# A change to a kernel

A Trainium2 kernel in Tile. Each change is traced through the code before it is run; then its result is given, and at the end why.

## The inputs

From the reference program:

~~~python
D_MODEL = 1024
BATCH = 1
SEQ = 1024
DEPTH = 1
DEC_BATCH = 8
DEC_SEQ = 16
PAST_LEN = 1024
CHUNK = 64
Q_BLOCK = 128
HG_HEADS = 4
HG_DK = 128
HG_DV = 128
MLA_HEADS = 4
MLA_NOPE = 128
MLA_ROPE = 64
MLA_V = 128
Q_LORA = 384
KV_LORA = 256
ROPE_THETA = 10000.0
MLA_SCALE = (MLA_NOPE + MLA_ROPE) ** -0.5
MIX_WIDTH = HG_HEADS * HG_DV + MLA_HEADS * MLA_V
IN_WIDTH = 2 * HG_HEADS * HG_DK + 2 * HG_HEADS * HG_DV + Q_LORA + KV_LORA + MLA_ROPE
D_FF = 2816
CONV_W = 3
EPS = 1e-6
kernel_name = 'hymba_hgrn2_mla_convglu_adaln_stream_step'
_drawn_inputs = setup_inputs
def setup_inputs(seed: int = 0) -> dict:
    key = jax.random.key(seed)
    ks = jax.random.split(key, 26)
    D = D_MODEL
    L = DEPTH
    def nrm(k, shape, scale):
        return jax.random.normal(k, shape, jnp.float32) * scale
    return {
        'x_prompt': nrm(ks[0], (BATCH, SEQ, D), 1.0),
        'x_sample': nrm(ks[1], (DEC_BATCH, DEC_SEQ, D), 1.0),
        'c_prompt': nrm(ks[2], (BATCH, D), 1.0),
        'c_sample': nrm(ks[3], (DEC_BATCH, D), 1.0),
        'cache_kv_latent': nrm(ks[4], (L, DEC_BATCH, PAST_LEN, KV_LORA), 1.0),
        'cache_k_rope': nrm(ks[5], (L, DEC_BATCH, PAST_LEN, MLA_ROPE), 1.0),
        'state_hgrn': nrm(ks[6], (L, DEC_BATCH, HG_HEADS, HG_DK, HG_DV), 0.5),
        'state_ffn_conv': nrm(ks[7], (L, DEC_BATCH, CONV_W - 1, D_FF), 1.0),
        'w_ada': nrm(ks[8], (L, D, 6 * D), 0.5 * D ** -0.5),
        'b_ada': nrm(ks[9], (L, 6 * D), 0.01),
        'norm_mix_gain': 1.0 + nrm(ks[10], (L, D), 0.02),
        'w_in': nrm(ks[11], (L, D, IN_WIDTH), D ** -0.5),
        'hg_lb_logits': nrm(ks[12], (L + 1, HG_HEADS * HG_DK), 0.1),
        'hg_norm_gain': 1.0 + nrm(ks[13], (L, HG_DV), 0.02),
        'mla_q_norm_gain': 1.0 + nrm(ks[14], (L, Q_LORA), 0.02),
        'mla_kv_norm_gain': 1.0 + nrm(ks[15], (L, KV_LORA), 0.02),
        'w_uq': nrm(ks[16], (L, Q_LORA, MLA_HEADS * (MLA_NOPE + MLA_ROPE)), Q_LORA ** -0.5),
        'w_uk': nrm(ks[17], (L, KV_LORA, MLA_HEADS, MLA_NOPE), KV_LORA ** -0.5),
        'w_uv': nrm(ks[18], (L, KV_LORA, MLA_HEADS, MLA_V), KV_LORA ** -0.5),
        'w_out': nrm(ks[19], (L, MIX_WIDTH, D), MIX_WIDTH ** -0.5),
        'norm_ffn_gain': 1.0 + nrm(ks[20], (L, D), 0.02),
        'w_up': nrm(ks[21], (L, D, 2 * D_FF), D ** -0.5),
        'conv_w': nrm(ks[22], (L, CONV_W, D_FF), CONV_W ** -0.5),
        'conv_b': nrm(ks[23], (L, D_FF), 0.01),
        'w_down': nrm(ks[24], (L, D_FF, D), D_FF ** -0.5),
        'final_norm_gain': 1.0 + nrm(ks[25], (D,), 0.02),
    }
def setup_inputs(seed=0):
    import zlib
    import numpy as np
    out = dict(_drawn_inputs(seed))
    spreads = {}
    factors = {'cache_kv_latent': 5.074,
     'cache_k_rope': 8.0,
     'norm_mix_gain': 2.996,
     'hg_norm_gain': 8.0,
     'mla_q_norm_gain': 8.0,
     'mla_kv_norm_gain': 3.011,
     'w_uq': 2.827,
     'w_uk': 3.138,
     'norm_ffn_gain': 8.876,
     'conv_b': 37.322,
     'final_norm_gain': 7.757}
    for name, (base, spread) in spreads.items():
        noise = np.random.default_rng([zlib.crc32(name.encode()), seed]).standard_normal(out[name].shape)
        drawn = base * np.exp(spread * noise) if base else spread * noise
        out[name] = __import__('jax').numpy.asarray(drawn.astype(out[name].dtype))
    for name, factor in factors.items():
        out[name] = (out[name] * factor).astype(out[name].dtype)
    return out
~~~

## The kernel

This version passes the check below. Parts that the changes do not touch are left out, as marked.

~~~python
import math
from contextlib import ExitStack
import numpy as np
import concourse.bacc as bacc
import concourse.bass as bass
import concourse.tile as tile
from concourse import mybir
from concourse.bass_utils import run_bass_kernel_spmd
F32 = mybir.dt.float32
F32R = mybir.dt.float32r
U8 = mybir.dt.uint8
AF = mybir.ActivationFunctionType
ALU = mybir.AluOpType
AX = mybir.AxisListType
P = 128
DM = 1024
SEQ = 1024
NB = 8
DS = 16
NSMP = NB * DS
T = SEQ + NSMP
PAST = 1024
HH = 4
QL = 384
KVL = 256
ROPE = 64
DFF = 2816
NFF = DFF // P
EPS = 1e-6
SCALE = (128 + 64) ** -0.5
HSCALE = 128 ** -0.5
KT = DM // P
TG = 384
NTG = 3
NT = T // P
EXT = 2 + SEQ + NB * (DS + 2)
CV = EXT - 2
NEG = -3.0e38
SH1, SC1, G1, SH2, SC2, G2 = range(6)
ADA_BLOCKS = (
# ... lines 41 to 45 left out
V_BADA = 0
V_GMIX = 48
V_GFFN = 56
V_GFIN = 64
V_QG = 72
V_KVG = 75
V_HGG = 77
V_LB = 78
V_CW = 86
V_CB = 152
NV = 174
LEVELS = (0, 1, 2, 4, 8, 16)
def _masks():
# ... lines 59 to 61 left out
    for i, h in enumerate(LEVELS):
        if h == 0:
            ok = s[:, None] == t[None, :]
        else:
            ok = (
                (s[:, None] // (2 * h) == t[None, :] // (2 * h))
# ... lines 68 to 70 left out
        m[:, i] = ok
    return m
def _rope_tables():
    half = ROPE // 2
    inv = (10000.0 ** (-np.arange(half) / half)).astype(np.float32)
    pos = np.concatenate([np.arange(SEQ), np.tile(PAST + np.arange(DS), NB)]).astype(np.float32)
    ang = (pos[None, :] * inv[:, None]).astype(np.float32)
    cos = np.cos(ang.astype(np.float64)).astype(np.float32)
    sin = np.sin(ang.astype(np.float64)).astype(np.float32)
    return np.tile(cos, (4, 1)), np.concatenate([-sin, sin, -sin, sin], 0)
def layout(i):
# ... lines 82 to 95 left out
    def unit(a):
        return a.reshape(a.shape[0] // P, P, a.shape[1]).transpose(1, 0, 2)
    def cols(a, o, n=P):
        return unit(a[:, o:o + n])
    kp = w[:, 2688:2752]
    r["w_in"] = c(np.stack(
        [cols(w, o + P * h) for h in range(HH) for o in (512, 1536, 0)]
        + [cols(w, 2048 + P * j) for j in range(5)]
        + [unit(np.concatenate([kp, kp], 1))]
    ))
    r["w_hi"] = c(np.stack([cols(w, 1024 + 256 * p, 256) for p in range(2)]))
# ... lines 107 to 110 left out
    ))
    r["w_uk"] = c(unit(g["w_uk"][0].reshape(KVL, HH * P)))
    r["w_uv"] = c(unit(g["w_uv"][0].reshape(KVL, HH * P)))
    r["w_ukT"] = c(g["w_uk"][0].transpose(2, 1, 0))
    lat = g["cache_kv_latent"][0]
    r["lat"] = c(lat.reshape(NB, 8, P, KVL).transpose(0, 2, 1, 3))
# ... lines 117 to 119 left out
    r["st_c"] = c(g["state_ffn_conv"][0].reshape(NB, 2, NFF, P).transpose(3, 2, 0, 1))
    wo = g["w_out"][0]
    r["w_out"] = c(np.stack([cols(wo, P * d) for d in range(KT)]))
    wu = g["w_up"][0]
    r["w_up"] = c(np.stack([np.stack([cols(wu, P * j), cols(wu, DFF + P * j)]) for j in range(NFF)]))
    r["w_down"] = c(g["w_down"][0].reshape(NFF, P, DM))
    def ch(a):
        return a.reshape(-1, P).T
    r["vecs"] = c(np.concatenate([
        ch(g["b_ada"][0]), ch(g["norm_mix_gain"][0]), ch(g["norm_ffn_gain"][0]),
# ... lines 130 to 139 left out
    co, si = _rope_tables()
    r["rope"] = c(np.stack([co, si]))
    return r
OUTS = {
    "y": (KT, P, T),
# ... lines 145 to 150 left out
def unlayout(o):
# ... lines 152 to 155 left out
    c = np.ascontiguousarray
    return (
        c(y[:SEQ]).reshape(1, SEQ, DM),
        c(y[SEQ:]).reshape(NB, DS, DM),
# ... lines 160 to 168 left out
class Layer:
    def __init__(self, tc, I, O, ctx):
        self.tc, self.nc, self.I, self.O = tc, tc.nc, I, O
        e = ctx.enter_context
        self.cp = e(tc.tile_pool(name="cp", bufs=1))
        self.wp = e(tc.tile_pool(name="wp", bufs=1))
        self.up = e(tc.tile_pool(name="up", bufs=1))
        self.pp = e(tc.tile_pool(name="pp", bufs=1, space=bass.MemoryType.PSUM))
        self.dp = e(tc.tile_pool(name="dp", bufs=1, space=bass.MemoryType.DRAM))
        self.n = 0
        self.lab = "k"
        self.bg, self.slow = [], []
    def name(self, s):
        self.n += 1
        import sys
        f = sys._getframe(2).f_code.co_name
        return f"{f}_{s}{self.n}"
    def u(self, shape=(P, T), dt=F32, s="u"):
        return self.up.tile(list(shape), dt, tag="u", bufs=24, name=self.name(s))
    def b(self, shape=(P, T), dt=F32, s="b"):
        return self.up.tile(list(shape), dt, tag="b", bufs=12, name=self.name(s))
    def s(self, shape, dt=F32):
        return self.up.tile(list(shape), dt, tag="s", bufs=5, name=self.name("s"))
    def t(self, n=1, k="t"):
        return self.up.tile([P, n], F32, tag="t", bufs=12, name=self.name(k))
    def ps(self, tag="mm"):
        return self.pp.tile([P, 512], F32, tag=tag, bufs=4, name=self.name(tag))
    def const(self, shape, dt=F32):
        return self.cp.tile(list(shape), dt, name=self.name("c"))
    def step(self, n):
        for _ in range(n):
            self.advance(self.bg)
        for _ in range(2):
            self.advance(self.slow)
    def advance(self, gens):
        for g in list(gens):
            if next(g, self) is self:
                gens.remove(g)
    def drain(self, gens=None):
        while gens or (gens is None and self.bg):
            self.advance(gens or self.bg)
    def wload(self, src, shape, eng=None):
        nc = self.nc
        raw, hi, lo = self.w(shape), self.w(shape, F32R), self.w(shape, F32R)
        nc.sync.dma_start(raw, src)
        nc.scalar.copy(hi, raw)
        (eng or nc.gpsimd).tensor_sub(lo, raw, hi.bitcast(F32))
        return hi, lo
    def w(self, shape, dt=F32):
        return self.wp.tile(list(shape), dt, tag="w", bufs=7, name=self.name("w"))
    def split(self, hi, lo, raw):
        self.nc.scalar.copy(hi, raw)
        self.nc.vector.tensor_sub(lo, raw, hi.bitcast(F32))
    def mm3(self, out, w, x, start, stop):
        mm = self.nc.tensor.matmul
        mm(out, lhsT=w[0], rhs=x[0], start=start, stop=False)
        mm(out, lhsT=w[0], rhs=x[1], start=False, stop=False)
        mm(out, lhsT=w[1], rhs=x[0], start=False, stop=stop)
    def rstd(self, r, v, l):
        nc = self.nc
        nc.scalar.activation(l, v, AF.Ln)
        nc.scalar.activation(r, l, AF.Exp, scale=-0.5)
        nc.vector.tensor_mul(l, r, r)
        nc.vector.scalar_tensor_tensor(l, v, -0.5, l, op0=ALU.mult, op1=ALU.mult)
        nc.vector.scalar_tensor_tensor(r, l, 1.5, r, op0=ALU.add, op1=ALU.mult)
    def ms(self, v, sq, n, tag="bg"):
        nc = self.nc
        w = sq.shape[-1]
        for o in range(0, w, 512):
            m = min(512, w - o)
            p = self.ps(tag)
            nc.tensor.matmul(p[:, :m], lhsT=self.ones, rhs=sq[:, o:o + m], start=True, stop=True)
            nc.vector.tensor_scalar(v[:, o:o + m], p[:, :m], 1.0 / n, EPS, op0=ALU.mult, op1=ALU.add)
    def explog(self):
        self.tc.keep_in_program_order(self.nc.scalar.preload_act_table_set("natural_log_exp_and_others"))
    def constants(self):
        nc, I = self.nc, self.I
# ... lines 246 to 252 left out
        ct = self.s([P, KT, 32])
        nc.sync.dma_start(ct, I["c"])
        nc.sync.dma_start(self.vec, I["vecs"])
        nc.sync.dma_start(cst, I["cst"])
        mf = self.s([P, len(LEVELS), 32])
        nc.sync.dma_start(mf, I["msk"])
        nc.vector.tensor_copy(self.msk, mf)
        sg = self.s([P, KT, 32])
# ... lines 261 to 263 left out
        V = self.vec
# ... lines 265 to 278 left out
        nc.vector.tensor_scalar(self.omlb, self.lb, -1.0, 1.0, op0=ALU.mult, op1=ALU.add)
    def ada_load(self, b, new=None):
        w = [(new or self.u)([P, 4, 256], s="wa") for _ in range(2)]
        for i in range(2):
            self.nc.sync.dma_start(w[i], self.I["w_ada"][b, :, 4 * i:4 * i + 4])
        return w
    def ada(self, b, w):
        nc = self.nc
        part = self.ps("bg")
# ... lines 288 to 296 left out
        res = self.ps("bg")
        for j in range(2):
            nc.tensor.matmul(res[:, 9 * j:9 * j + 9], lhsT=sb[:, P * j:P * j + P], rhs=self.sel, start=True, stop=True)
        for j, (m, i) in enumerate(ADA_BLOCKS[b]):
# ... lines 301 to 303 left out
            if m in (SC1, SC2):
                g = (V_GMIX if m == SC1 else V_GFFN) + i
                nc.vector.tensor_scalar(o, r, bias, self.vec[:, g:g + 1], op0=ALU.add, op1=ALU.mult)
            else:
                nc.vector.tensor_scalar_add(o, r, bias)
        yield
    def ada_rest(self):
        for b in range(8, 24):
            w = self.ada_load(b, self.b)
            yield
            yield from self.ada(b, w)
    def smod(self, m, i):
        return self.mod[:, m, i, 1:9].unsqueeze(2).to_broadcast([P, NB, DS])
    def modulate(self, t, kt, sc, sh, lo, hi):
        nc = self.nc
        n = min(hi, SEQ)
        if n > lo:
            nc.scalar.activation(t[:, lo:n], t[:, lo:n], AF.Identity, bias=self.mod[:, sh, kt, 0:1], scale=self.mod[:, sc, kt, 0:1])
        if hi > SEQ:
            v = t[:, SEQ:T].rearrange("p (b t) -> p b t", t=DS)
            nc.vector.tensor_mul(v, v, self.smod(sc, kt))
            nc.vector.tensor_add(v, v, self.smod(sh, kt))
    def front(self):
        nc, I = self.nc, self.I
        self.lab = "fr"
        cs = [slice(TG * g, TG * g + TG) for g in range(NTG)]
        xs = [self.b(s="x") for _ in range(KT)]
        acc, v, r = self.b(), self.b(), self.b()
        def load(g):
            for kt in range(KT):
                nc.sync.dma_start(xs[kt][:, cs[g]], I["x"][kt, :, cs[g]])
        def stats(g):
            for kt in range(KT):
                self.sumsq(acc[:, cs[g]], xs[kt][:, cs[g]], kt == 0, nc.vector)
            self.ms(v[:, cs[g]], acc[:, cs[g]], DM, "mm")
            self.rstd(r[:, cs[g]], v[:, cs[g]], acc[:, cs[g]])
# ... lines 340 to 347 left out
        banks = [self.ps("mm") for _ in range(4)] + [self.ps("bg") for _ in range(2)]
        def prep(kt, g):
            x = xs[kt]
            nc.gpsimd.tensor_mul(x[:, cs[g]], x[:, cs[g]], r[:, cs[g]])
            self.modulate(x, kt, SC1, SH1, TG * g, TG * g + TG)
            self.split(h[kt][0][:, cs[g]], h[kt][1][:, cs[g]], x[:, cs[g]])
        def mult(kt, g):
            for i in range(2):
                self.mm3(banks[3 * i + g][:, :TG], (ws[i][0][:, kt], ws[i][1][:, kt]), (h[kt][0][:, cs[g]], h[kt][1][:, cs[g]]), kt == 0, kt == KT - 1)
# ... lines 357 to 381 left out
        return outs
    def unit(self, j, scale=None, steps=3, new=None):
        nc = self.nc
        w = self.wload(self.I["w_in"][j], [P, KT, P])
# ... lines 386 to 414 left out
    def hgrn(self, hd, hf, hg, hq, v):
        nc, I = self.nc, self.I
# ... lines 417 to 431 left out
        A = self.s([P, NT, 32])
        AF_ = self.b([P, NT, P], s="AF")
        nc.gpsimd.memset(AF_, 0.0)
        for li, h in enumerate(LEVELS + (32,)):
# ... lines 436 to 438 left out
            else:
                X = self.b(s="X")
                def vw(a, i):
                    return a[:, :ns].rearrange("p (n two h) -> p n two h", two=2, h=h)[:, :, i]
# ... lines 443 to 452 left out
                ts = vw(Pa, 1)[:, :, h - 1:h].to_broadcast([P, n, h])
                nc.gpsimd.tensor_add(vw(Sa, 0), vw(Sa, 0), ts)
                nc.vector.tensor_add(vw(Pa, 1), vw(Pa, 1), tf)
                xl = xr = X
            yield
            pb = self.ps("bg")
# ... lines 459 to 473 left out
            if h == 0:
                nc.vector.tensor_mul(A, pv, mb)
            else:
                nc.vector.copy_predicated(A[:, :nt], mb, pv)
            yield
        for c in range(0, P, 32):
            nc.vector.tensor_copy(AF_[c:c + 32, :, c:c + 32], A[c:c + 32])
        X = self.b([P, 8, 2, 64], s="X")
        def half(a, i):
            return a[:, :SEQ].rearrange("p (j c t) -> p j c t", c=2, t=64)[:, :, i]
        nc.scalar.activation(X[:, :, 0], half(Sa, 0), AF.Exp)
        nc.scalar.activation(X[:, :, 1], half(Pa, 1), AF.Exp)
# ... lines 486 to 494 left out
        pb = self.ps("bg")
# ... lines 496 to 498 left out
        yield
        nc.gpsimd.tensor_mul(Sa, Sa, k)
        nc.vector.tensor_mul(hq, hq, Pa)
        kn = self.b([P, NT, P], s="kn")
        for o in range(0, NT, 4):
            m = min(4, NT - o)
            pb = self.ps("bg")
# ... lines 506 to 509 left out
        S = self.b([P, 8, P], s="S")
        for o in range(0, 8, 4):
            pb = self.ps("bg")
            for j in range(o, o + 4):
                nc.tensor.matmul(pb[:, P * (j - o):P * (j - o) + P], lhsT=kn[:, j], rhs=v[:, j], start=True, stop=True)
            for j in range(o, o + 4):
                u = pb[:, P * (j - o):P * (j - o) + P]
                if j == 0:
                    nc.vector.tensor_copy(S[:, 0], u)
                else:
                    nc.vector.scalar_tensor_tensor(S[:, j], S[:, j - 1], Pa[:, P * j + P - 1:P * j + P], u, op0=ALU.mult, op1=ALU.add)
            yield
        nc.scalar.dma_start(self.O["sp_o"][hd], S[:, 7])
        vb = self.b([P, NB, P], s="vb")
        nc.gpsimd.tensor_mul(vb, v[:, 8:9].to_broadcast([P, NB, P]), self.bmask.unsqueeze(2).to_broadcast([P, NB, P]))
        sn = self.b([P, NB, P], s="sn")
        dec = Pa[:, SEQ:].rearrange("p (b t) -> p b t", t=DS)[:, :, DS - 1:DS].to_broadcast([P, NB, P])
        nc.gpsimd.tensor_mul(sn, s0, dec)
        for o in range(0, NB, 4):
            pb = self.ps("bg")
# ... lines 530 to 536 left out
            pb = self.ps("bg")
# ... lines 538 to 551 left out
        vv, r = self.b(s="vv"), self.b(s="r")
        self.ms(vv, sq, P)
        yield
        self.rstd(r, vv, sq)
        nc.gpsimd.tensor_mul(gate, gate, ot)
        nc.vector.tensor_mul(ot, gate, r)
        nc.scalar.dma_start(self.mix[hd], ot)
        yield
    def phase_b(self):
        self.mix = [self.dp.tile([P, T], F32, name=self.name("mix")) for _ in range(8)]
        first = self.front()
        vs = [None] * HH
        for hd in range(HH):
            if hd == 0:
                hf, hg = first
            else:
                hf, hg = self.unit(3 * hd), self.unit(3 * hd + 1)
            hq = self.unit(3 * hd + 2, HSCALE)
            if hd % 2 == 0:
                vs[hd], vs[hd + 1] = self.vpair(hd // 2)
            self.drain()
            self.bg.append(self.hgrn(hd, hf, hg, hq, vs[hd]))
            if hd == 0:
                self.slow.append(self.ada_rest())
    def normed(self, tiles, g, n):
        nc, V = self.nc, self.vec
        acc, sq = self.b(s="acc"), self.b(s="sq")
        nc.scalar.activation(acc, tiles[0], AF.Square)
        for t in tiles[1:]:
            nc.scalar.activation(sq, t, AF.Square)
            nc.vector.tensor_add(acc, acc, sq)
        yield
        v, r = self.b(s="v"), sq
        self.ms(v, acc, n)
        yield
        self.rstd(r, v, acc)
        yield
        for i, t in enumerate(tiles):
            nc.vector.scalar_tensor_tensor(t, t, V[:, g + i:g + i + 1], r, op0=ALU.mult, op1=ALU.mult)
    def rope(self, t):
        nc = self.nc
        q = self.b(s="rq")
        for i in range(4):
            d, e = 32 * i, 32 * (i ^ 1)
            nc.sync.dma_start(q[d:d + 32], t[e:e + 32])
        yield
        nc.gpsimd.tensor_mul(t, t, self.cos)
        nc.vector.tensor_mul(q, q, self.sin)
        nc.vector.tensor_add(t, t, q)
        yield
    def latent_q(self, cq):
        yield from self.normed(cq, V_QG, QL)
        for t in cq:
            hi, lo = self.u(dt=F32R, s="cqh"), self.u(dt=F32R, s="cql")
            self.split(hi, lo, t)
            self.cqs.append((hi, lo))
            yield
    def latent_kv(self, lat):
        nc = self.nc
        yield from self.normed(lat, V_KVG, KVL)
        for j, t in enumerate(lat):
            nc.scalar.dma_start(self.O["lat_o"][j], t)
            hi, lo = self.b([P, SEQ], F32R, s="lh"), self.b([P, SEQ], F32R, s="ll")
            self.split(hi, lo, t[:, :SEQ])
            nc.gpsimd.tensor_copy(self.lat_s[:, j], t[:, SEQ:])
            self.lats.append((hi, lo))
            yield
    def rope_k(self, kp):
        nc = self.nc
        yield from self.rope(kp)
        nc.scalar.dma_start(self.O["kpe_o"], kp[:ROPE])
        self.kph, self.kpl = self.b([P, SEQ], F32R, s="kh"), self.b([P, SEQ], F32R, s="kl")
        self.split(self.kph, self.kpl, kp[:, :SEQ])
        nc.gpsimd.tensor_copy(self.kp_s, kp[:, SEQ:])
        yield
    def rope_q(self, h, rr):
        nc = self.nc
        yield from self.rope(rr)
        a, b = self.u([P, SEQ], F32R, s="qs"), self.u([P, SEQ], F32R, s="qs")
        nc.scalar.copy(a[:64], rr[:64, :SEQ])
        nc.vector.tensor_sub(a[64:], rr[:64, :SEQ], a[:64].bitcast(F32))
        nc.scalar.copy(b[64:], rr[64:, :SEQ])
        nc.vector.tensor_sub(b[:64], rr[64:, :SEQ], b[64:].bitcast(F32))
        self.qs[h], self.qs[h + 1] = a, b
        for j in range(2):
            src = rr[64 * j:64 * j + 64, SEQ:].rearrange("p (b t) -> p b t", t=DS)
            for d in range(2):
                nc.vector.tensor_copy(self.qp_s[64 * d:64 * d + 64, :, h + j], src)
        yield
    def mla_in(self):
        nc, I, V = self.nc, self.I, self.vec
        cq = [self.unit(12 + j, steps=4) for j in range(3)]
        kp = self.unit(17, steps=4)
        self.drain()
        self.smp = self.b([P, 7, P], s="smp")
        self.lat_s, self.kp_s, self.qn_s = self.smp[:, :2], self.smp[:, 2], self.smp[:, 3:]
        self.cqs, self.lats = [], []
        self.cos, self.sin = self.b(s="cos"), self.b(s="sin")
        nc.sync.dma_start(self.cos, I["rope"][0])
        nc.sync.dma_start(self.sin, I["rope"][1])
        self.bg.append(self.latent_q(cq))
        lat = [self.unit(15, steps=2, new=self.b)]
        self.drain()
        self.bg.append(self.rope_k(kp))
        lat.append(self.unit(16, steps=2, new=self.b))
        self.drain()
        self.bg.append(self.latent_kv(lat))
        self.q, self.qs = [None] * HH, [None] * HH
        self.qp_s = self.b([P, NB, HH, DS], s="qps")
        order = (4, 0, 1, 5, 2, 3)
        wq = {}
        for n, u in enumerate(order):
            if n % 2 == 0:
                pr = order[n:n + 2]
                raw, hi, lo = self.w([P, 2, 3, P]), self.w([P, 2, 3, P], F32R), self.w([P, 2, 3, P], F32R)
                for i, j in enumerate(pr):
                    nc.sync.dma_start(raw[:, i], I["w_uq"][:, j])
                self.split(hi, lo, raw)
                for i, j in enumerate(pr):
                    wq[j] = (hi[:, i], lo[:, i])
            w = wq[u]
            if u < 4:
                hi, lo = self.u([P, SEQ], F32R, s="qh"), self.u([P, SEQ], F32R, s="ql")
                self.q[u] = (hi, lo)
            else:
                raw = self.u(s="qr")
            for g in range(NTG):
                c = slice(TG * g, TG * g + TG)
                p = self.ps()
                for k in range(3):
                    self.mm3(p[:, :TG], (w[0][:, k], w[1][:, k]), (self.cqs[k][0][:, c], self.cqs[k][1][:, c]), k == 0, k == 2)
                if u >= 4:
                    nc.scalar.copy(raw[:, c], p[:, :TG])
                else:
                    m = min(TG, SEQ - TG * g)
                    c = slice(TG * g, TG * g + m)
                    nc.scalar.copy(hi[:, c], p[:, :m])
                    nc.vector.tensor_sub(lo[:, c], p[:, :m], hi[:, c].bitcast(F32))
                    if m < TG:
                        nc.scalar.copy(self.qn_s[:, u], p[:, m:TG])
                self.step(1)
            if u >= 4:
                self.bg.append(self.rope_q(2 * (u - 4), raw))
        self.drain()
    def keys(self, pr):
        nc = self.nc
        K = []
        for h in (2 * pr, 2 * pr + 1):
            hi, lo = self.u([P, SEQ], F32R, s="Kh"), self.u([P, SEQ], F32R, s="Kl")
            for o in (0, 512):
                p = self.ps()
                for c in range(2):
                    w = [a[:, c, P * h:P * h + P] for a in self.wuk]
                    self.mm3(p, w, [a[:, o:o + 512] for a in self.lats[c]], c == 0, c == 1)
                nc.scalar.copy(hi[:, o:o + 512], p)
                nc.vector.tensor_sub(lo[:, o:o + 512], p, hi[:, o:o + 512].bitcast(F32))
            K.append((hi, lo))
        V = []
        for q in range(2):
            hi, lo = self.u([P, 4, 256], F32R, s="Vh"), self.u([P, 4, 256], F32R, s="Vl")
            for j in range(4):
                p = self.ps()
                o = 512 * q + P * j
                for c in range(2):
                    w = [a[:, c, 256 * pr:256 * pr + 256] for a in self.wuv]
                    self.mm3(p[:, :256], [a[:, o:o + P] for a in self.lats[c]], w, c == 0, c == 1)
                nc.scalar.copy(hi[:, j], p[:, :256])
                nc.vector.tensor_sub(lo[:, j], p[:, :256], hi[:, j].bitcast(F32))
            V.append((hi, lo))
        return K, V
    def softmax(self, pieces):
        nc = self.nc
        mx = []
        for p, _ in pieces:
            m = self.t()
            nc.vector.tensor_reduce(m, p, axis=AX.X, op=ALU.max)
            mx.append(m)
        m = mx[0]
        for o in mx[1:]:
# ... lines 731 to 733 left out
        for p, d in pieces:
            l = self.t()
            nc.scalar.activation(d, p, AF.Exp, bias=m, accum_out=l)
            ls.append(l)
        l = ls[0]
        for o in ls[1:]:
            nc.vector.tensor_add(l, l, o)
        nc.vector.reciprocal(l, l)
        return l
    def scores(self, h, pj, K):
        nc, mm = self.nc, self.nc.tensor.matmul
# ... lines 745 to 748 left out
        for i in (2 * pj, 2 * pj + 1):
# ... lines 750 to 755 left out
            for b in range(nch):
# ... lines 757 to 762 left out
                mm(p, lhsT=qs[r0:r0 + 64, c], rhs=self.kpl[r0:r0 + 64, k], start=False, stop=True)
                pieces.append((p, pt[:, k]))
            nc.vector.memset(pieces[-1][0][:64, w - 64:], NEG)
            l = self.softmax(pieces)
            nc.vector.tensor_scalar_mul(pt[:, :n], pt[:, :n], l)
            Ps.append(pt)
        return Ps
    def values(self, h, pj, Ps, V):
        nc = self.nc
        po = self.ps("bg")
        nk = 2 * pj + 2
        Ts = []
        for k in range(0, nk, 2):
            pb = self.ps("bg")
            last = k == nk - 2
            w = 384 if last else 512
            nc.tensor.transpose(pb[:, 0:128], Ps[0][:, P * k:P * k + P], self.ident)
            nc.tensor.transpose(pb[:, 128:256], Ps[1][:, P * k:P * k + P], self.ident)
            if not last:
                nc.tensor.transpose(pb[:, 256:384], Ps[0][:, P * k + P:P * k + 256], self.ident)
            nc.tensor.transpose(pb[:, w - 128:w], Ps[1][:, P * k + P:P * k + 256], self.ident)
            t = self.b([P, 2, 512], F32R, s="T")
            nc.scalar.copy(t[:, 0, :w], pb[:, :w])
            nc.vector.tensor_sub(t[:, 1, :w], pb[:, :w], t[:, 0, :w].bitcast(F32))
            Ts.append(t)
        for k in range(nk):
            vv = [a[:, k % 4, P * (h % 2):P * (h % 2) + P] for a in V[k // 4]]
            t = Ts[k // 2]
            if k == nk - 1:
                self.mm3(po[:, 128:256], vv, (t[:, 0, 256:384], t[:, 1, 256:384]), False, True)
            else:
                c = slice(256 * (k % 2), 256 * (k % 2) + 256)
                self.mm3(po[:, :256], vv, (t[:, 0, c], t[:, 1, c]), k == 0, False)
        o = self.s([P, 256])
        nc.scalar.copy(o, po[:, :256])
        nc.scalar.dma_start(self.mix[4 + h][:, 256 * pj:256 * pj + 256], o)
    def sample_mla(self):
        nc, I, mm = self.nc, self.I, self.nc.tensor.matmul
        wk = self.b([P, HH, KVL], s="wkT")
        nc.sync.dma_start(wk, I["w_ukT"])
        ql = self.b([P, 2, NB, HH, DS], s="qlat")
        for c in range(2):
            p = self.ps("bg")
# ... lines 806 to 810 left out
        p = self.ps("bg")
# ... lines 812 to 815 left out
        for pr in range(NB // 2):
            bs = (2 * pr, 2 * pr + 1)
            lT, ln_ = [], []
            kp = self.u([P, PAST], s="kp")
            nc.sync.dma_start(kp, I["kpeT"][pr])
            for b in bs:
                a = [self.u([P, PAST], s="lT") for _ in range(2)]
                for c in range(2):
                    nc.sync.dma_start(a[c], I["latT"][b, :, c])
                lT.append(a)
            for b in bs:
                a = [self.u([P, 4, KVL], s="ln") for _ in range(2)]
                for c in range(2):
                    nc.sync.dma_start(a[c], I["lat"][b, :, 4 * c:4 * c + 4])
                ln_.append(a)
            pt = self.b([P, T], s="Ps")
            nc.gpsimd.memset(pt[:, PAST:], 0.0)
            def score(d, o, w):
                for j, b in enumerate(bs):
                    r = slice(64 * j, 64 * j + 64)
                    if o < PAST:
                        sl = slice(o, o + w)
                        k = [lT[j][c][:, sl] for c in range(2)] + [kp[r, sl]]
                    else:
                        sl = slice(DS * b, DS * b + DS)
                        k = [self.lat_s[:, c, sl] for c in range(2)] + [self.kp_s[r, sl]]
                    for c in range(2):
                        mm(d[r, :w], lhsT=ql[:, c, b], rhs=k[c], start=c == 0, stop=False, tile_position=(0, 64 * j))
                    mm(d[r, :w], lhsT=self.qp_s[r, b], rhs=k[2], start=False, stop=True, tile_position=(64 * j, 64 * j))
            new = self.s([P, DS])
            pb = self.ps("bg")
            score(pb, PAST, DS)
            nc.scalar.copy(new, pb[:, :DS])
            ps = []
            for o in (0, 512):
                ps.append(self.ps("bg"))
                score(ps[-1], o, 512)
                yield
            mx = [self.t() for _ in range(3)]
            for o, a in enumerate((ps[0], ps[1], new)):
                nc.vector.tensor_reduce(mx[o], a, axis=AX.X, op=ALU.max)
            nc.vector.tensor_max(mx[0], mx[0], mx[1])
# ... lines 858 to 862 left out
            for j, b in enumerate(bs):
                r = slice(64 * j, 64 * j + 64)
                nc.scalar.activation(pt[r, PAST + DS * b:PAST + DS * b + DS], new[r], AF.Exp, bias=mx[0][r], accum_out=ls[2][r])
            nc.vector.tensor_add(ls[0], ls[0], ls[1])
            nc.vector.tensor_add(ls[0], ls[0], ls[2])
# ... lines 868 to 870 left out
            PT = self.u([P, NT, P], s="PT")
            for o in range(0, NT, 4):
                m = min(4, NT - o)
                pb = self.ps("bg")
# ... lines 875 to 878 left out
            po = self.ps("bg")
            for k in range(NT):
                for j in range(2):
                    rhs = ln if k == 8 else ln_[j][k // 4][:, k % 4]
                    mm(po[64 * j:64 * j + 64, :KVL], lhsT=PT[:, k, 64 * j:64 * j + 64], rhs=rhs, start=k == 0, stop=k == NT - 1, tile_position=(0, 64 * j))
            ol = self.s([P, KVL])
            nc.scalar.copy(ol, po[:, :KVL])
            yield
            pb = self.ps("bg")
# ... lines 888 to 892 left out
            yield
        wv = self.u([P, 2, 512], s="wv")
        nc.sync.dma_start(wv, I["w_uv"])
        pb = self.ps("bg")
        for h in range(HH):
            for c in range(2):
                mm(pb[:, P * h:P * h + P], lhsT=wv[:, c, P * h:P * h + P], rhs=ql[:, c, :, h], start=c == 0, stop=c == 1)
        os_ = self.u([P, HH, P], s="os")
        nc.scalar.copy(os_, pb.rearrange("p (h t) -> p h t", t=P))
        for h in range(HH):
            nc.scalar.dma_start(self.mix[4 + h][:, SEQ:], os_[:, h])
        yield
    def phase_c(self):
        nc = self.nc
        self.mla_in()
        self.wuk, self.wuv = [], []
        for a, n in ((self.wuk, "w_uk"), (self.wuv, "w_uv")):
            raw, hi, lo = self.w([P, 2, 512]), self.u([P, 2, 512], F32R), self.u([P, 2, 512], F32R)
            nc.sync.dma_start(raw, self.I[n])
            self.split(hi, lo, raw)
            a += [hi, lo]
        pend = None
        for pr in range(2):
            K, V = self.keys(pr)
            if pr == 1:
                self.bg.append(self.sample_mla())
            for i in range(2):
                h = 2 * pr + i
                for pj in range(4):
                    Ps = self.scores(h, pj, K[i])
                    if pend:
                        self.values(*pend)
                    pend = (h, pj, Ps, V)
                    self.step(1)
        self.values(*pend)
    def mixed(self, g):
        nc = self.nc
        ms = []
        for k in range(0, KT, 3):
            n = min(3, KT - k)
            raw, hi, lo = self.u([P, 3, TG], s="mr"), self.u([P, 3, TG], F32R, s="mh"), self.u([P, 3, TG], F32R, s="ml")
            for i in range(n):
                nc.sync.dma_start(raw[:, i], self.mix[k + i][:, TG * g:TG * g + TG])
            self.split(hi[:, :n], lo[:, :n], raw[:, :n])
            ms += [(hi[:, i], lo[:, i]) for i in range(n)]
        return ms
    def proj_out(self, g, ms):
        nc = self.nc
        c = slice(TG * g, TG * g + TG)
        acc = self.s([P, TG])
        for d in range(KT):
            w = self.wload(self.I["w_out"][d], [P, KT, P])
            p = self.ps()
            for k in range(KT):
                self.mm3(p[:, :TG], (w[0][:, k], w[1][:, k]), ms[k], k == 0, k == KT - 1)
            self.residual(self.x2[d], p, d, g, G1)
            self.sumsq(acc, self.x2[d][:, c], d == 0)
            self.step(1)
        return acc
    def sumsq(self, acc, x, first, eng=None):
        nc = self.nc
        eng = eng or nc.gpsimd
        if first:
            nc.scalar.activation(acc, x, AF.Square)
        else:
            sq = self.s([P, TG])
            nc.scalar.activation(sq, x, AF.Square)
            eng.tensor_add(acc, acc, sq)
    def norm2(self, g, acc):
        nc = self.nc
        c = slice(TG * g, TG * g + TG)
        r, v = self.s([P, TG]), self.s([P, TG])
        self.ms(v, acc, DM)
        self.rstd(r, v, acc)
        for d in range(KT):
            t = self.u([P, T], s="t")
            nc.vector.tensor_mul(t[:, c], self.x2[d][:, c], r)
            self.modulate(t, d, SC2, SH2, TG * g, TG * g + TG)
            self.split(self.h2[d][0][:, c], self.h2[d][1][:, c], t[:, c])
    def phase_d(self):
        nc, I = self.nc, self.I
        self.x2 = [self.b(s="x2") for _ in range(KT)]
        for d in range(KT):
            nc.sync.dma_start(self.x2[d], I["x"][d])
        accs = [self.proj_out(g, self.mixed(g)) for g in range(2)]
        self.drain()
        ms = self.mixed(2)
        self.h2 = [(self.u(dt=F32R, s="h2h"), self.u(dt=F32R, s="h2l")) for _ in range(KT)]
        for g in range(2):
            self.norm2(g, accs[g])
        self.norm2(2, self.proj_out(2, ms))
    def residual(self, x2, p, d, g, m):
        nc = self.nc
        lo = TG * g
        hi = min(lo + TG, SEQ)
        nc.vector.scalar_tensor_tensor(x2[:, lo:hi], p[:, :hi - lo], self.mod[:, m, d, 0:1], x2[:, lo:hi], op0=ALU.mult, op1=ALU.add)
        if hi - lo < TG:
            t = self.s([P, P])
            nc.vector.tensor_mul(t.rearrange("p (b t) -> p b t", t=DS), p[:, hi - lo:TG].rearrange("p (b t) -> p b t", t=DS), self.smod(m, d))
            nc.vector.tensor_add(x2[:, SEQ:], x2[:, SEQ:], t)
    def ffn(self):
        nc, I, V = self.nc, self.I, self.vec
        sin, sout = self.s([P, NFF, NB, 2]), self.s([P, NFF, 9, 2])
        nc.sync.dma_start(sin, I["st_c"])
        GR = 2
        for q in range(0, NFF, GR):
            gs = []
            ext, cv, wa, wv, gt, pv = {}, {}, {}, {}, {}, {}
            def up_a(j, gg):
                if j not in ext:
                    ext[j] = self.b([P, EXT], s="ext")
                    wa[j] = self.wload(I["w_up"][j, 0], [P, KT, P])
                    nc.gpsimd.memset(ext[j][:, :2], 0.0)
                    nc.gpsimd.tensor_copy(self.seqs(ext[j], 2)[:, :, :2], sin[:, j])
                for g in gg:
                    p = self.ps()
                    self.gemm(p, wa[j], g)
                    lo, hi = TG * g, min(TG * g + TG, SEQ)
                    nc.scalar.copy(ext[j][:, 2 + lo:2 + hi], p[:, :hi - lo])
                    if hi - lo < TG:
                        nc.scalar.copy(self.seqs(ext[j], 2)[:, :, 2:], p[:, hi - lo:TG].rearrange("p (b t) -> p b t", t=DS))
            def conv(j):
                e = ext[j]
                nc.gpsimd.tensor_copy(sout[:, j, :8], e[:, SEQ:SEQ + 18 * 8].rearrange("p (n c) -> p n c", c=18)[:, :, :2])
                nc.gpsimd.tensor_copy(sout[:, j, 8], e[:, EXT - 2:])
                c = cv[j] = self.b([P, EXT], s="cv")
                w = [V[:, V_CW + NFF * i + j:V_CW + NFF * i + j + 1] for i in range(3)]
                nc.vector.tensor_scalar(c[:, :CV], e[:, :CV], w[0], V[:, V_CB + j:V_CB + j + 1], op0=ALU.mult, op1=ALU.add)
                for i in (1, 2):
                    nc.vector.scalar_tensor_tensor(c[:, :CV], e[:, i:i + CV], w[i], c[:, :CV], op0=ALU.mult, op1=ALU.add)
                nc.scalar.activation(c[:, :CV], c[:, :CV], AF.Gelu)
            def up_v(j, gg):
                if j not in wv:
                    wv[j] = self.wload(I["w_up"][j, 1], [P, KT, P])
                for g in gg:
                    pv[j, g] = self.ps()
                    self.gemm(pv[j, g], wv[j], g)
            def gate(j):
                t = self.b(s="g")
                c = cv[j]
                for g in range(NTG):
                    p = pv[j, g]
                    lo, hi = TG * g, min(TG * g + TG, SEQ)
                    nc.vector.tensor_mul(t[:, lo:hi], c[:, lo:hi], p[:, :hi - lo])
                    if hi - lo < TG:
                        nc.vector.tensor_mul(
                            t[:, SEQ:].rearrange("p (b t) -> p b t", t=DS),
                            self.seqs(c, 2)[:, :, :DS], p[:, hi - lo:TG].rearrange("p (b t) -> p b t", t=DS))
                gh, gl = self.u(dt=F32R, s="gh"), self.u(dt=F32R, s="gl")
                self.split(gh, gl, t)
                gs.append((gh, gl))
            js = range(q, q + GR)
            if q == 0:
                for j in js:
                    up_a(j, (0, 1))
                up_v(0, (0, 1))
                for j in js:
                    up_a(j, (2,))
                    conv(j)
                up_v(0, (2,))
                gate(0)
                up_v(1, (0, 1, 2))
                gate(1)
            else:
                for j in js:
                    up_a(j, (0, 1, 2))
                    conv(j)
                    up_v(j, (0, 1, 2))
                    gate(j)
            ws = [self.wload(I["w_down"][j], [P, DM]) for j in js]
            end = q + GR == NFF
            order = [(d, g) for g in range(NTG) for d in range(KT)] if end else [(d, g) for d in range(KT) for g in range(NTG)]
            for d, g in order:
                c = slice(TG * g, TG * g + TG)
                p = self.ps("bg")
                for i in range(GR):
                    self.mm3(p[:, :TG], [a[:, P * d:P * d + P] for a in ws[i]], [a[:, c] for a in gs[i]], i == 0, i == GR - 1)
                self.residual(self.x2[d], p, d, g, G2)
                if end:
                    if d == 0:
                        acc = self.s([P, TG])
                    self.sumsq(acc, self.x2[d][:, c], d == 0)
                    if d == KT - 1:
                        self.final(g, acc)
        nc.scalar.dma_start(self.O["cv_o"], sout)
    def seqs(self, a, o):
        return a[:, SEQ + o:SEQ + o + NB * (DS + 2)].rearrange("p (b t) -> p b t", t=DS + 2)
    def gemm(self, p, w, g):
        c = slice(TG * g, TG * g + TG)
        for k in range(KT):
            self.mm3(p[:, :TG], (w[0][:, k], w[1][:, k]), [a[:, c] for a in self.h2[k]], k == 0, k == KT - 1)
    def final(self, g, acc):
        nc = self.nc
        c = slice(TG * g, TG * g + TG)
        v, r = self.s([P, TG]), self.s([P, TG])
        self.ms(v, acc, DM, "mm")
        self.rstd(r, v, acc)
        for d in range(KT):
            y = self.u([P, TG], s="y")
            gain = self.vec[:, V_GFIN + d:V_GFIN + d + 1]
            if d % 3 == 2:
                nc.gpsimd.tensor_mul(y, self.x2[d][:, c], r)
                nc.scalar.mul(y, y, gain)
            else:
                nc.vector.scalar_tensor_tensor(y, self.x2[d][:, c], gain, r, op0=ALU.mult, op1=ALU.mult)
            nc.sync.dma_start(self.O["y"][d, :, c], y)
def body(tc, I, O):
    with ExitStack() as ctx:
        L = Layer(tc, I, O, ctx)
        L.constants()
        L.phase_b()
        L.phase_c()
        L.phase_d()
        L.ffn()
def kernel(**inputs):
    arrays = layout(inputs)
    nc = bacc.Bacc("TRN2", target_bir_lowering=False, num_devices=1)
    I = {k: nc.dram_tensor(f"in_{k}", a.shape, mybir.dt.from_np(a.dtype), kind="ExternalInput").ap() for k, a in arrays.items()}
    O = {k: nc.dram_tensor(f"out_{k}", list(s), F32, kind="ExternalOutput").ap() for k, s in OUTS.items()}
    with tile.TileContext(nc) as tc:
        body(tc, I, O)
    r = run_bass_kernel_spmd(nc, [{f"in_{k}": a for k, a in arrays.items()}], core_ids=[0])
    return unlayout({k: r.results[0][f"out_{k}"] for k in OUTS})
~~~

## The check

Each version is built for the chip and then run in the instruction-level simulator with its race detector on. The run must end, and the outputs must be finite and agree with the reference within bounds. A version can fail by a data race, a semaphore race, a deadlock, NaN or inf, wrong values, a read of memory that it has not written, or a refusal by the build. The simulator fills memory that was never written with NaN and refuses most reads of bytes that still belong to an earlier tile. Tile gives a tile its slot at its first write; tiles of one tag take their slots in the order in which the code first writes them, while other ready work may be reordered; a deadlock over slots is found when the kernel is built. The race detector takes semaphore waits and drains, with what follows from them, as order. Queue order serves between TensorE's matmuls and transposes, except in the row-tile case below; on another engine it does not order a compute instruction's write after an earlier compute instruction's read, whatever the distance. It also counts as data races, when nothing orders them, two engines on one PSUM bank and 32-partition quadrant, reads included; two matmuls from different row tiles of one tiling mode into one bank and quadrant; and two Pool instructions in which different Q7 cores both read or both write the same 16 partitions, the cores being counted from each operand's start partition. A wait on an engine's compute instruction covers its earlier compute instructions. Most reads of SBUF or PSUM bytes last written under another tensor's name are refused, padding included.

## Change 1, to the kernel above

~~~diff
--- before.py
+++ after.py
@@ -1,5 +1,6 @@
 import math
 from contextlib import ExitStack
+from itertools import chain
 import numpy as np
 import concourse.bacc as bacc
 import concourse.bass as bass
@@ -188,7 +189,7 @@
     def b(self, shape=(P, T), dt=F32, s="b"):
         return self.up.tile(list(shape), dt, tag="b", bufs=12, name=self.name(s))
     def s(self, shape, dt=F32):
-        return self.up.tile(list(shape), dt, tag="s", bufs=5, name=self.name("s"))
+        return self.up.tile(list(shape), dt, tag="s", bufs=6, name=self.name("s"))
     def t(self, n=1, k="t"):
         return self.up.tile([P, n], F32, tag="t", bufs=12, name=self.name(k))
     def ps(self, tag="mm"):
@@ -588,9 +589,9 @@
         yield
         for i, t in enumerate(tiles):
             nc.vector.scalar_tensor_tensor(t, t, V[:, g + i:g + i + 1], r, op0=ALU.mult, op1=ALU.mult)
-    def rope(self, t):
-        nc = self.nc
-        q = self.b(s="rq")
+    def rope(self, t, new):
+        nc = self.nc
+        q = new(s="rq")
         for i in range(4):
             d, e = 32 * i, 32 * (i ^ 1)
             nc.sync.dma_start(q[d:d + 32], t[e:e + 32])
@@ -618,7 +619,7 @@
             yield
     def rope_k(self, kp):
         nc = self.nc
-        yield from self.rope(kp)
+        yield from self.rope(kp, self.b)
         nc.scalar.dma_start(self.O["kpe_o"], kp[:ROPE])
         self.kph, self.kpl = self.b([P, SEQ], F32R, s="kh"), self.b([P, SEQ], F32R, s="kl")
         self.split(self.kph, self.kpl, kp[:, :SEQ])
@@ -626,7 +627,7 @@
         yield
     def rope_q(self, h, rr):
         nc = self.nc
-        yield from self.rope(rr)
+        yield from self.rope(rr, self.u)
         a, b = self.u([P, SEQ], F32R, s="qs"), self.u([P, SEQ], F32R, s="qs")
         nc.scalar.copy(a[:64], rr[:64, :SEQ])
         nc.vector.tensor_sub(a[64:], rr[:64, :SEQ], a[:64].bitcast(F32))
@@ -669,6 +670,13 @@
                 self.split(hi, lo, raw)
                 for i, j in enumerate(pr):
                     wq[j] = (hi[:, i], lo[:, i])
+            if n == 3:
+                self.wuk, self.wuv = [], []
+                for a, m in ((self.wuk, "w_uk"), (self.wuv, "w_uv")):
+                    raw, hi, lo = self.w([P, 2, 512]), self.u([P, 2, 512], F32R), self.u([P, 2, 512], F32R)
+                    nc.sync.dma_start(raw, self.I[m])
+                    self.split(hi, lo, raw)
+                    a += [hi, lo]
             w = wq[u]
             if u < 4:
                 hi, lo = self.u([P, SEQ], F32R, s="qh"), self.u([P, SEQ], F32R, s="ql")
@@ -905,12 +913,6 @@
     def phase_c(self):
         nc = self.nc
         self.mla_in()
-        self.wuk, self.wuv = [], []
-        for a, n in ((self.wuk, "w_uk"), (self.wuv, "w_uv")):
-            raw, hi, lo = self.w([P, 2, 512]), self.u([P, 2, 512], F32R), self.u([P, 2, 512], F32R)
-            nc.sync.dma_start(raw, self.I[n])
-            self.split(hi, lo, raw)
-            a += [hi, lo]
         pend = None
         for pr in range(2):
             K, V = self.keys(pr)
@@ -923,7 +925,7 @@
                     if pend:
                         self.values(*pend)
                     pend = (h, pj, Ps, V)
-                    self.step(1)
+                    self.step(2)
         self.values(*pend)
     def mixed(self, g):
         nc = self.nc
@@ -941,13 +943,13 @@
         c = slice(TG * g, TG * g + TG)
         acc = self.s([P, TG])
         for d in range(KT):
-            w = self.wload(self.I["w_out"][d], [P, KT, P])
+            w = self.wload(self.I["w_out"][d], [P, KT, P], nc.vector)
             p = self.ps()
             for k in range(KT):
                 self.mm3(p[:, :TG], (w[0][:, k], w[1][:, k]), ms[k], k == 0, k == KT - 1)
             self.residual(self.x2[d], p, d, g, G1)
-            self.sumsq(acc, self.x2[d][:, c], d == 0)
-            self.step(1)
+            self.sumsq(acc, self.x2[d][:, c], d == 0, nc.vector)
+            self.step(2)
         return acc
     def sumsq(self, acc, x, first, eng=None):
         nc = self.nc
@@ -963,8 +965,12 @@
         c = slice(TG * g, TG * g + TG)
         r, v = self.s([P, TG]), self.s([P, TG])
         self.ms(v, acc, DM)
+        yield
         self.rstd(r, v, acc)
+        yield
         for d in range(KT):
+            if d % 2 == 1:
+                yield
             t = self.u([P, T], s="t")
             nc.vector.tensor_mul(t[:, c], self.x2[d][:, c], r)
             self.modulate(t, d, SC2, SH2, TG * g, TG * g + TG)
@@ -978,9 +984,10 @@
         self.drain()
         ms = self.mixed(2)
         self.h2 = [(self.u(dt=F32R, s="h2h"), self.u(dt=F32R, s="h2l")) for _ in range(KT)]
-        for g in range(2):
-            self.norm2(g, accs[g])
-        self.norm2(2, self.proj_out(2, ms))
+        self.bg.append(chain(self.norm2(0, accs[0]), self.norm2(1, accs[1])))
+        acc = self.proj_out(2, ms)
+        self.drain()
+        self.bg.append(self.norm2(2, acc))
     def residual(self, x2, p, d, g, m):
         nc = self.nc
         lo = TG * g
@@ -1007,6 +1014,7 @@
                 for g in gg:
                     p = self.ps()
                     self.gemm(p, wa[j], g)
+                    self.step(2)
                     lo, hi = TG * g, min(TG * g + TG, SEQ)
                     nc.scalar.copy(ext[j][:, 2 + lo:2 + hi], p[:, :hi - lo])
                     if hi - lo < TG:
@@ -1046,6 +1054,7 @@
                 for j in js:
                     up_a(j, (0, 1))
                 up_v(0, (0, 1))
+                self.drain()
                 for j in js:
                     up_a(j, (2,))
                     conv(j)
@@ -1071,9 +1080,12 @@
                 if end:
                     if d == 0:
                         acc = self.s([P, TG])
-                    self.sumsq(acc, self.x2[d][:, c], d == 0)
+                    self.sumsq(acc, self.x2[d][:, c], d == 0, nc.vector if g == NTG - 1 else nc.gpsimd)
                     if d == KT - 1:
-                        self.final(g, acc)
+                        self.bg.append(self.final(g, acc))
+                    elif d > 2:
+                        self.step(1)
+        self.drain()
         nc.scalar.dma_start(self.O["cv_o"], sout)
     def seqs(self, a, o):
         return a[:, SEQ + o:SEQ + o + NB * (DS + 2)].rearrange("p (b t) -> p b t", t=DS + 2)
@@ -1086,7 +1098,9 @@
         c = slice(TG * g, TG * g + TG)
         v, r = self.s([P, TG]), self.s([P, TG])
         self.ms(v, acc, DM, "mm")
+        yield
         self.rstd(r, v, acc)
+        yield
         for d in range(KT):
             y = self.u([P, TG], s="y")
             gain = self.vec[:, V_GFIN + d:V_GFIN + d + 1]
@@ -1096,6 +1110,7 @@
             else:
                 nc.vector.scalar_tensor_tensor(y, self.x2[d][:, c], gain, r, op0=ALU.mult, op1=ALU.mult)
             nc.sync.dma_start(self.O["y"][d, :, c], y)
+        yield
 def body(tc, I, O):
     with ExitStack() as ctx:
         L = Layer(tc, I, O, ctx)
~~~

### Trace

1. The hunks, in order.
- `chain` is imported.
- Tag `s` grows from 5 to 6 slots.
- `rope` takes an allocator `new`: `rope_k` gives `self.b`, `rope_q` gives `self.u`.
- The `w_uk`/`w_uv` load (2 `w` raws, 4 `u` tiles) moves from `phase_c` to `n == 3` of the loop in `mla_in`.
- `phase_c` and `proj_out` call `step(2)` instead of `step(1)`; `proj_out` moves two kinds of operation from Pool to VectorE.
- `norm2` becomes a generator. Groups 0 and 1 run as a chain inside `proj_out(2)`; group 2 runs inside the first `up_a` calls of `ffn`, with a new `drain`.
- `final` becomes a generator driven by `step(1)` and a last `drain`; its last group's `sumsq` add moves to VectorE.

2. Space. The largest printed `s` tile is `sout`, 22·9·2·4 = 1584 bytes, 1600 padded to 32. Printed pools: `u` 24·4608 = 110592; `b` 12·4704 (EXT = 1170, 4680 bytes padded) = 56448; `w` 7·4096 = 28672; `t` 12·32 = 384; `s` 6·1600 = 9600. The sum is 205696. The Trainium skill's SBUF page gives about 208 KiB usable, so about 7,100 remain for `cp`. The constants' shapes are left out. The uses in sight (`mod` 6·8·9·4 = 1728, `vec` 704, `ones` and `ident` 512 each, mask bytes and small vectors) come to about 4 KB. The total cannot be closed to the byte, but nothing printed exceeds the space.

3. `rope`. Is `q` complete before it is read? Four DMAs fill `q[d:d + 32]` for d = 0, 32, 64, 96, all 128 partitions and all T columns. `self.u(s="rq")` has shape [P, T], as `self.b` had. The partition starts are unchanged, and the following `tensor_mul(q, q, self.sin)` has both inputs at partition 0. Closed.

4. The moved weights. Do the names clash? At `n == 3`, `u` is 5, so `raw, hi, lo` left by the new block are overwritten: `raw = self.u(s="qr")`, and the `u >= 4` branch reads only `raw`. `w = wq[u]` holds views taken earlier. `m` is a string there, reassigned by `m = min(...)` before its next numeric use at n = 4. `keys` reads `self.wuk` only after `mla_in`. Closed.

5. Slots of `u` in `mla_in`, in program order. After the drained first units, live at n = 3 are `cqs` 6, q[0] and q[1] 4, and the first `rope_q` results 2 (it was appended after n = 0 and had six steps in n = 1, 2). The weights make 16, `qr` 17. At n = 4: q[2] gives 19; the first step writes `rq`, 20, which has its last read in the second; the third step writes `a, b`, 21, after which `qr` dies. At n = 5: q[3] gives 22. The limit is 24. In `w`, the pair's `hi, lo` are live plus one short raw, then the next three: under 7. Tag `b` only loses tiles.

6. `phase_c` with `step(2)`. Can the faster sample generator overfill `u`? In pair 1: K 4, V 4, q[2] and q[3] 4, qs 2, making 14; one sample pair adds `kp` 1, `lT` 4, `ln_` 4, making 23. By the time `PT` is written, `kp` and `lT` have had their last reads. The next pair's loads follow the previous pair's last reads, so a second pair does not add to the first. The tag of the score tiles `pt` is in left-out lines of `scores`; this peak, all heads' operands with one sample pair, already occurred early in h = 2 under `step(1)`, so faster advance only moves later, identical pairs there. In `b`: `kh`, `kl`, `smp`, `qps`, `qlat`, `Ps` 6, with up to four `T`, is 10 of 12.

7. PSUM for the same. Across a yield the sample holds at most `ps[0]` and `ps[1]`; `values` adds `po` and one `pb` at a time: 4 of 4 in tag `bg`. The double advance runs after `values` has finished its program text, so it adds no other coincidence. Closed.

8. `norm2` as a chain. Does `advance` cope? `next(g, self)` returns None at each yield and `self` at exhaustion; `chain` accepts the default likewise. Resumes for group 0: `ms`; `rstd`; d = 0; d = 1, 2; d = 3, 4; d = 5, 6; then d = 7 followed directly by group 1's `ms`. `proj_out(2)` gives 16 advances and `drain` finishes any rest.

9. Slots of `s` there. At d = 0 of `proj_out(2)`: the residual's `t` dies, then acc0, acc1, acc2, v0 and r0 are live: 5. Between two steps only one temporary (`t`, then `sq`) is live, with v0 or r0 no longer both needed after `rstd`. Peak stays within 6. The sixth slot even covers an `sq` beside the five.

10. Slots of `u` there. `ms` of group 2 keeps 6 tiles (three `mh`, three `ml`), `h2` 16, `t` 1: 23 of 24. Each `h2[d]` is first written in order d after its `t`. Tag-order allocation and a feasible program order leave the earliest unfinished instruction a slot, so no cycle closes.

11. Reads of `h2`. Does `ffn` read an unwritten column? `up_a(j, (0, 1))` and `up_v(0, (0, 1))` read columns 0..767, written by groups 0 and 1 before the `drain` in `phase_d`. Group 2 needs seven resumes; four `gemm` calls bring 8 advances, and the inserted `self.drain()` stands before `up_a(j, (2,))`. Columns 768..1151 are therefore written first in program order, which Tile turns into waits. `x2` of group 2 was finished in `proj_out(2)`. The `ms` bank is `bg`, while `p` and `pv` hold `mm`: `pv` 2 plus one `p`, 3 of 4.

12. `final`. `acc` goes in as an argument, so the rebinding at the next d == 0 does no harm. For g = 1: d = 3 runs `ms`, d = 4 `rstd`, d = 5 the output loop, d = 6 ends it. Live in `s`: `sout`, acc0, acc1, v0, r0 at 5, and `sq` is dead by the step; `sin` had its last read in the last `up_a`. For g = 2 the residual's `t` comes and dies before `sq`. Group 2's `final` runs in the `drain`. Each `final` reads columns of `x2` completed for its group, disjoint from later residual writes. Its `mm` bank is free then.

13. Engine moves. `tensor_sub(lo, raw, hi.bitcast(F32))` and `tensor_add(acc, acc, sq)` on VectorE have SBUF operands, all starting at partition 0: the Trainium skill's VectorE page ties its hang to inputs in different quadrants, not the case here. Fewer Pool instructions leave fewer Q7 overlaps.

14. `slow`. The `ada_rest` generator still gets two advances per `step` call; no call before the first use of the SC2 or G2 modulation is removed, and the new ones in `up_a` only add. Norm2(0) now comes later than before relative to those calls. Closed.

15. Forecast. No step reached a failure. The riskiest new access is `gemm` reading group 2 of `h2`, closed by `self.drain()` before `up_a(j, (2,))`; next are the `s` slots, closed by `bufs=6`. Left over are the unseen constants in the space sum and the hidden tag of `pt`. The version is expected to pass.

Verdict before the run: it passes the check (chance of passing: 85 in 100).

### Result

The version passed the check.

## Why change 1 passed

A near version deadlocked:

~~~text
DeadlockException: Deadlock detected!
Tile norm2_s1189_7658 (needed by I-7669, InstActivation from kernel.py::230) is waiting for a slot of tag 's' of pool 'up' (bufs=5); all of that tag's slots are held by norm2_s1190_7659, norm2_s1193_7664, proj_out_s1032_6833, proj_out_s1118_7303, proj_out_s1183_7621.
Tile proj_out_mm1238_7916 (needed by I-7917, InstMatmult from kernel.py::224) is waiting for a slot of tag 'mm' of pool 'pp' (bufs=4); all of that tag's slots are held by proj_out_mm1198_7684, proj_out_mm1210_7752, proj_out_mm1224_7830, proj_out_mm1232_7878.
[cut]
~~~

From that version to this one:

~~~diff
--- before.py
+++ after.py
@@ -1,4 +1,5 @@
 import math
 from contextlib import ExitStack
+from itertools import chain
 import numpy as np
 import concourse.bacc as bacc
@@ -189,5 +190,5 @@
         return self.up.tile(list(shape), dt, tag="b", bufs=12, name=self.name(s))
     def s(self, shape, dt=F32):
-        return self.up.tile(list(shape), dt, tag="s", bufs=5, name=self.name("s"))
+        return self.up.tile(list(shape), dt, tag="s", bufs=6, name=self.name("s"))
     def t(self, n=1, k="t"):
         return self.up.tile([P, n], F32, tag="t", bufs=12, name=self.name(k))
@@ -984,6 +985,5 @@
         ms = self.mixed(2)
         self.h2 = [(self.u(dt=F32R, s="h2h"), self.u(dt=F32R, s="h2l")) for _ in range(KT)]
-        for g in range(2):
-            self.bg.append(self.norm2(g, accs[g]))
+        self.bg.append(chain(self.norm2(0, accs[0]), self.norm2(1, accs[1])))
         acc = self.proj_out(2, ms)
         self.drain()
~~~

The place most likely to break is tag `s` while `norm2(0)` and `norm2(1)` run beside `proj_out(2)`.

The near version appended both generators to `bg`, so one `advance` runs the `ms` of both before either reaches `rstd`. That writes both `v` tiles while three `acc` tiles are live. The message lists them: two `norm2` tiles and three `proj_out` tiles hold all five slots. `norm2_s1189_7658`, likely group 0's `r`, waits for its first write in `activation(r, l, AF.Exp, scale=-0.5)`. Its `v` and `acc` die only when that `rstd` finishes, so the wait closes on itself. The `mm` line is likely a consequence: in group 2 every `residual` needs a `t` from `s` before its bank is freed.

`chain(self.norm2(0, accs[0]), self.norm2(1, accs[1]))` starts group 1's `ms` only after group 0's last `d`. The peak is then three `acc`, one `v` and one `r`, five, and `rstd` frees two. `bufs=6` adds one slot; it would also give the interleaved order its sixth tile. Either alone looks sufficient by count; not run. The deciding rule, a slot at first write in tag order, is Tile's, and the message confirms it.

On a chip. No chip run of this version is shown, and a pass in the simulator leaves that open.

The trace in hindsight. The forecast was right. Steps 8 and 9 decided it: serial resumes, then acc0, acc1, acc2, v0 and r0, five live in `s`. Step 15 credits `bufs=6` alone for the slots; the `chain` already holds the count at five.

Step 4 is false in "`raw, hi, lo` left by the new block are overwritten": at `n == 3` only `raw` is rebound; `hi, lo` are rebound at n = 4, before their next use.

The result settles, for build and simulator, the space sum with its unprinted constants and the hidden tag of `pt`. Steps 2, 5, 6, 7 and 14 rested in part on left-out lines.

To carry over. When straight-line code becomes generators that advance in turn, count each tag's tiles at the point where every generator has written its first tiles and none has reached its last read, together with the caller's live tiles.
